# A change to a kernel

A Trainium2 kernel in Tile for eight cores. Each change is traced through the code before it is run; then its result is given, and at the end why.

## The inputs

From the reference program:

~~~python
D_MODEL = 1024
BATCH = 1
SEQ = 512
DEPTH = 2
D_MIX = D_MODEL
HG_HEADS = 4
HG_DK = 64
HG_DV = 64
HG_QK = HG_HEADS * HG_DK
HG_W = HG_HEADS * HG_DV
GD_HEADS = 4
GD_DK = 128
GD_DV = 128
GD_QK = GD_HEADS * GD_DK
GD_W = GD_HEADS * GD_DV
RG_W = D_MIX - HG_W - GD_W
RG_BLOCKS = 4
RG_BD = RG_W // RG_BLOCKS
RG_C = 8.0
CONV_W = 4
D_FF = 2816
CHUNK = 64
EPS = 1e-6
SPLIT_SIZES = (HG_QK, HG_QK, HG_W, HG_W, GD_QK, GD_QK, GD_W, GD_W, GD_HEADS, GD_HEADS, RG_W, RG_W)
SPLIT_POINTS = tuple(int(p) for p in np.cumsum(SPLIT_SIZES)[:-1])
N_IN = int(sum(SPLIT_SIZES))
kernel_name = 'hybrid_hgrn2_gdn_rglru_macaron'
~~~

The reference program's inputs, by name, type and shape, before any split over the cores:

~~~text
x: bfloat16 [1, 512, 1024]
norm_ffn1: bfloat16 [2, 1024]
ffn1_gate: bfloat16 [2, 1024, 2816]
ffn1_up: bfloat16 [2, 1024, 2816]
ffn1_down: bfloat16 [2, 2816, 1024]
norm_mix: bfloat16 [2, 1024]
w_in: bfloat16 [2, 1024, 3592]
hg_lb: bfloat16 [2, 256]
hg_norm_w: bfloat16 [2, 64]
gd_conv_w: bfloat16 [2, 4, 1536]
gd_a_log: bfloat16 [2, 4]
gd_dt_bias: bfloat16 [2, 4]
gd_norm_w: bfloat16 [2, 128]
rg_conv_w: bfloat16 [2, 4, 256]
rg_conv_b: bfloat16 [2, 256]
rg_wr: bfloat16 [2, 4, 64, 64]
rg_br: bfloat16 [2, 256]
rg_wi: bfloat16 [2, 4, 64, 64]
rg_bi: bfloat16 [2, 256]
rg_lambda: bfloat16 [2, 256]
w_out: bfloat16 [2, 1024, 1024]
norm_ffn2: bfloat16 [2, 1024]
ffn2_gate: bfloat16 [2, 1024, 2816]
ffn2_up: bfloat16 [2, 1024, 2816]
ffn2_down: bfloat16 [2, 2816, 1024]
norm_final: bfloat16 [1024]
~~~

## The kernel

This version passes the check below. Parts that the changes do not touch are left out, as marked.

~~~python
import math
import einops
import ml_dtypes
import numpy as np
import concourse.bass as bass
from concourse import mybir
from concourse.kernels.custom_comms import mesh
A = mybir.AluOpType
F = mybir.ActivationFunctionType
BF = mybir.dt.bfloat16
F32 = mybir.dt.float32
I32 = mybir.dt.int32
G = [list(range(8))]
AB = ("core_a", "core_b")
ALL = ("core_a", "core_b", "hbm")
NEG = -1.0e30
EPS = 1e-6
D, SEQ, DFF = 1024, 512, 352
TS = 256
NH = SEQ // TS
TW = TS // 8
MT = ((0, 128), (128, 128), (256, 96))
class View:
    __slots__ = ("t", "p0", "p1", "idx", "chain")
    def __init__(self, t, p0, p1, idx, chain):
        self.t, self.p0, self.p1, self.idx, self.chain = t, p0, p1, idx, chain
    def _with(self, idx, *step, p0=None, p1=None):
        return View(self.t, self.p0 if p0 is None else p0, self.p1 if p1 is None else p1, idx, self.chain + (step,))
    def __getitem__(self, key):
        k = key if isinstance(key, tuple) else (key,)
        a, b, _ = k[0].indices(self.p1 - self.p0)
        return self._with(self.idx[k[1:]], "__getitem__", (key,), {}, p0=self.p0 + a, p1=self.p0 + b)
    def rearrange(self, pat, **kw):
        lhs, rhs = (s.strip() for s in pat.split("->"))
        assert lhs.startswith("p ") and rhs.startswith("p ")
        return self._with(einops.rearrange(self.idx, f"{lhs[2:]} -> {rhs[2:]}", **kw), "rearrange", (pat,), kw)
    def unsqueeze(self, d):
        return self._with(np.expand_dims(self.idx, d - 1), "unsqueeze", (d,), {})
    def to_broadcast(self, shape):
        return self._with(np.broadcast_to(self.idx, shape[1:]), "to_broadcast", (shape,), {})
    def bitcast(self, dt):
        return self._with(self.idx, "bitcast", (dt,), {})
    @property
    def mask(self):
        m = np.zeros(self.t.size, np.uint8)
        m[self.idx.reshape(-1)] = 1
        return int.from_bytes(np.packbits(m).tobytes(), "big")
    def real(self):
        r = self.t.real
        for m, a, k in self.chain:
            r = getattr(r, m)(*a, **k)
        return r
class LTile:
    def __init__(self, pool, shape, dt, name, tag, bufs):
        self.pool, self.shape, self.dt, self.name, self.tag, self.bufs = pool, list(shape), dt, name, tag or name, bufs
        self.size = int(np.prod(shape[1:]))
        self.acc, self.ops, self.left, self.real, self.lastpe = [], 0, 0, None, None
        pool.order.setdefault(self.tag, []).append(self)
    def __getitem__(self, key):
        return View(self, 0, self.shape[0], np.arange(self.size).reshape(self.shape[1:]), ())[key]
class LPool:
    def __init__(self, pool, psum=False, inorder=()):
        self.pool, self.psum, self.inorder, self.order, self.free = pool, psum, inorder, {}, {}
    def tile(self, shape, dt, name, tag=None, bufs=1):
        return LTile(self, shape, dt, name, tag, bufs)
class Op:
    __slots__ = ("alts", "preds", "succs", "np", "prio", "end", "eng", "opens", "tiles", "i")
LAT = {"SP": 0.3, "CC": 0.35}
class Recorder:
    def __init__(self, nc):
        self.nc, self.ops = nc, []
        self.engs = {"PE": nc.tensor, "ACT": nc.scalar, "DVE": nc.vector, "POOL": nc.gpsimd, "SP": nc.sync}
    def add(self, alts, outs, ins_):
        op = Op()
        op.alts, op.preds, op.succs, op.i = alts, {}, [], len(self.ops)
        acc = [(v, True) for v in outs] + [(v, False) for v in ins_]
        op.tiles = list({id(v.t): v.t for v, _ in acc}.values())
        op.opens = [t for t in op.tiles if t.ops == 0]
        for v, w in acc:
            t, m = v.t, v.mask
            for o, ow, p0, p1, om in t.acc:
                if o is not op and (w or ow) and p0 < v.p1 and v.p0 < p1 and om & m:
                    op.preds[o.i] = o
            if t.pool.psum and w and alts[0][0] == "PE":
                if t.lastpe is not None:
                    op.preds[t.lastpe.i] = t.lastpe
                t.lastpe = op
        for v, w in acc:
            if w and v.p0 == 0 and v.p1 == v.t.shape[0]:
                m = v.mask
                v.t.acc = [a for a in v.t.acc if a[4] & ~m]
            v.t.acc.append((op, w, v.p0, v.p1, v.mask))
        for t in op.tiles:
            t.ops += 1
        self.ops.append(op)
        return op
    def call(self, eng, meth, a, k, cost=None, table=None):
        args = list(a) + list(k.values())
        o = k["out"] if "out" in k else a[0]
        outs = [o] if isinstance(o, View) else []
        ins_ = [x for x in args if isinstance(x, View) and x is not o]
        f = getattr(self.engs[eng], meth)
        def issue():
            f(*[x.real() if isinstance(x, View) else x for x in a],
              **{n: x.real() if isinstance(x, View) else x for n, x in k.items()})
        return (eng, issue, cost if cost is not None else self.cost(eng, meth, o, ins_, k), table), outs, ins_
    @staticmethod
    def cost(eng, meth, o, ins_, k):
        n = max([o.idx.size] + [v.idx.size for v in ins_ if eng != "PE"])
        slow = any(v.t.pool.psum for v in ins_ + [o]) or meth == "scalar_tensor_tensor"
        f32 = any(v.t.dt == F32 for v in ins_ + [o] if v.idx.size > 1)
        if eng == "PE":
            n = o.idx.size
            return 0.012 + n * (0.0016 if f32_in(ins_) else 0.00055)
        if eng == "DVE":
            if meth == "tensor_tensor_scan":
                return 0.07 + n * 0.002
            if meth == "tensor_tensor":
                return 0.07 + n * (0.0005 if not slow and not f32 else 0.00104)
            return 0.07 + n * (0.00104 if slow else 0.0005)
        if eng == "POOL":
            return 0.11 + n * (0.002 if meth == "tensor_tensor" else 0.001)
        return 0.05 + n * 0.00085 + (0.1 if any(isinstance(k.get(q), View) for q in ("scale", "bias")) else 0)
    def run(self):
        ops = self.ops
        for op in ops:
            for q in op.preds.values():
                q.succs.append(op)
            op.np, op.end = len(op.preds), None
        for op in reversed(ops):
            e, c = op.alts[0][0], op.alts[0][2]
            c = sum(c) if e == "CC" else c
            lat = LAT.get(e, 0.2)
            op.prio = c + max([s.prio + (lat if s.alts[0][0] != e or e not in ("PE",) else 0) for s in op.succs], default=0)
            for t in op.tiles:
                t.left = t.ops
        free = {e: 0.0 for e in ("PE", "ACT", "DVE", "POOL", "SP", "CC", "DMA")}
        table = "e"
        ready = [op for op in ops if op.np == 0]
# ... lines 140 to 145 left out
        while ready:
            best = {}
            cands = []
            for op in ready:
                est0 = 0.0
                ok = True
                need = {}
                for t in op.tiles:
                    if t.real is not None:
                        continue
                    key = (id(t.pool), t.tag)
                    if t.tag in t.pool.inorder and t.pool.order[t.tag][opened.get(key, 0)] is not t:
                        ok = False
                        break
                    av = [x for x in slots[key].values() if x is not None]
                    if not av:
                        ok = False
                        break
                    est0 = max(est0, min(av))
                if not ok:
                    continue
                for a in op.alts:
                    e = a[0]
                    est = est0
                    for q in op.preds.values():
                        same = q.eng == e
                        est = max(est, q.end + (0.0 if same and e in ("PE", "SP") else 0.12 if same else LAT.get(q.eng, 0.2)))
                    st = max(est, free[e])
                    c = (sum(a[2]) if e == "CC" else a[2]) + (1.28 if a[3] and a[3] != table else 0)
                    cands.append((e, st, st + c, op, a, est))
                    if e not in best or st < best[e]:
                        best[e] = st
            assert cands, ("stuck", len(order), [(o.i, o.alts[0][0], [(t.name, t.tag, t.real is not None) for t in o.tiles]) for o in ready[:40]], [(k[1], v) for k, v in slots.items() if None in v.values()])
            pick = None
            for e, st, en, op, a, est in cands:
                if st > best[e] + 0.04:
                    continue
                if len(op.alts) > 1 and en > min(x[2] for x in cands if x[3] is op) + 1e-9:
                    continue
                pen = 6.0 if a[3] and a[3] != table else 0.0
                k = (best[e], -(op.prio - pen))
                if pick is None or k < pick[0]:
                    pick = (k, e, st, en, op, a, est)
            if pick is None:
                e, st, en, op, a, est = min(cands, key=lambda x: x[2])
            else:
                _, e, st, en, op, a, est = pick
            if e == "CC":
                d0 = max(st + a[2][0], free["DMA"])
                free["DMA"] = d0 + a[2][1]
                en, free["CC"] = free["DMA"], st + 0.1
            elif e == "SP":
                d0 = max(st + 1.9, free["DMA"])
                free["DMA"] = d0 + a[2]
                en, free["SP"] = free["DMA"], max(st + 0.06, free["DMA"] - 8.0)
            else:
                free[e] = en
            if a[3]:
                table = a[3]
            op.end, op.eng = en, e
            for t in op.tiles:
                key = (id(t.pool), t.tag)
                if t.real is None:
                    s = min((x, b) for b, x in slots[key].items() if x is not None)[1]
                    slots[key][s] = None
                    t.slot = s
                    opened[key] = opened.get(key, 0) + 1
                    t.real = t.pool.pool.tile(t.shape, t.dt, name=t.name, tag=f"{t.tag}.{s}", bufs=1)
                t.left -= 1
                if t.left == 0:
                    slots[key][t.slot] = en + 0.2
            a[1]()
            order.append(op)
            ready.remove(op)
            for s in op.succs:
                s.np -= 1
                if s.np == 0:
                    ready.append(s)
        assert len(order) == len(ops)
        return max(op.end for op in ops)
def f32_in(ins_):
    return all(v.t.dt == F32 for v in ins_)
class Eng:
    def __init__(self, rec, eng):
        self.rec, self.eng = rec, eng
    def __getattr__(self, meth):
        def f(*a, **k):
            alt, o, i = self.rec.call(self.eng, meth, a, k)
            return self.rec.add([alt], o, i)
        return f
def input_shard_spec():
# ... lines 237 to 254 left out
def _consts():
# ... lines 256 to 258 left out
    lv = [((r // (4 * b) == c // (4 * b)) & (r // b > c // b)).astype(np.float32) for b in (1, 4, 16)]
    lv.append(((r >= 64) & (c < 64)).astype(np.float32) + eye)
    bfs = [eye] + lv + [x.T for x in lv[:3]]
    bfs += [np.where(r < c, 0, NEG), np.where(r <= c, 0, NEG)]
    bfs.append(((r // 16 == c // 16) & (r <= c)).astype(np.float32))
    bfs.append(np.ones((128, 128), np.float32))
    bfs.append((r // 16 == np.arange(8)[None, :]).astype(np.float32))
    bfs.append((r // 64 == np.arange(2)[None, :]).astype(np.float32))
    bf = np.concatenate([x.astype(np.float32) for x in bfs], 1).astype(ml_dtypes.bfloat16)
    f = [eye, (r <= c).astype(np.float32), np.ones((128, 128)), np.tile((i % 16 != 0).astype(np.float32), (128, 1))]
    return bf, np.concatenate([x.astype(np.float32) for x in f], 1)
def kernel(tc, ins, outs):
    nc = tc.nc
    rec = Recorder(nc)
    V, P, PE, SY = (Eng(rec, e) for e in ("DVE", "POOL", "PE", "SP"))
    out = outs[0]
# ... lines 275 to 278 left out
    def act(o, i, f=F.Copy, **k):
        alt, ov, iv = rec.call("ACT", "activation", (o, i, f), k, table=None if f in (F.Copy, F.Identity, F.Square) else "l" if f == F.Ln else "e")
        return rec.add([alt], ov, iv)
    def cpy(o, i):
        alts = [rec.call("ACT", "activation", (o, i, F.Copy), {})[0], rec.call("DVE", "tensor_copy", (o, i), {})[0]]
        return rec.add(alts, [o], [i])
    def mul(o, a, b):
        alts = [rec.call(e, "tensor_tensor", (o, a, b, A.mult), {})[0] for e in ("DVE", "POOL")]
        return rec.add(alts, [o], [a, b])
    def sub(o, a, b):
        alts = [rec.call(e, "tensor_tensor", (o, a, b, A.subtract), {})[0] for e in ("DVE", "POOL")]
        return rec.add(alts, [o], [a, b])
    def dma(out, in_, us):
        alt, ov, iv = rec.call("SP", "dma_start", (), dict(out=out, in_=in_), cost=us)
        return rec.add([alt], ov, iv)
    def mesh_op(o, i, cost, **kw):
        def issue():
            mesh.tile_mesh_einops_device(tc, o.real(), i.real(), replica_groups=G, **kw)
        return rec.add([("CC", issue, cost, None)], [o], [i])
    def tt(o, a, b, op):
        return V.tensor_tensor(o, a, b, op)
    def ts(o, a, s1, op0, s2=None, op1=A.bypass):
        if s2 is None:
            return V.tensor_scalar(o, a, s1, None, op0)
        return V.tensor_scalar(o, a, s1, s2, op0, op1)
    def stt(o, a, s, op0, b, op1):
        return V.scalar_tensor_tensor(o, a, s, b, op0, op1)
    with (
# ... lines 307 to 310 left out
    ):
        cp, wp, wk = LPool(cp_), LPool(wp_), LPool(wk_, inorder=("CS", "hs", "Sn", "Sbn"))
        rp = mx = cp
        pp = LPool(pp_, psum=True, inorder=("g", "h", "o"))
        def psf(tag, bufs, shape=(128, 512), dt=F32):
            return pp.tile(list(shape), dt, name=tag, tag=tag, bufs=bufs)
        def psm(shape=(128, 512), dt=F32, tag="g"):
            return psf(tag, 2, shape, dt)
        xin = cp.tile([64, D], BF, name="xin")
# ... lines 320 to 324 left out
        cb = cp.tile([128, cbn.shape[1]], BF, name="cb")
        cf = cp.tile([128, cfn.shape[1]], F32, name="cf")
        dma(out=cb[:], in_=cbd[:], us=1.2)
        cbk = [cb[:, 128 * j:128 * (j + 1)] for j in range(11)]
        idb, lvl, lvlT = cbk[0], cbk[1:5], cbk[5:8]
# ... lines 330 to 332 left out
        nw = cp.tile([128, 7, 8], F32, name="nw")
        nwb = cp.tile([128, 7, 8], BF, name="nwb")
        def load_nw(j, ap):
            dma(out=nwb[:, j, :], in_=ap.rearrange("(k p) -> p k", p=128), us=0.45)
        load_nw(0, ins["norm_ffn1"][0])
        wff = {}
        def load_ffn(name, l):
            wg = wp.tile([128, 8, DFF], BF, name=f"{name}g{l}", tag="ffg", bufs=2)
            wu = wp.tile([128, 8, DFF], BF, name=f"{name}u{l}", tag="ffu", bufs=2)
            wd = wp.tile([128, 3, D], BF, name=f"{name}d{l}", tag="ffd", bufs=2)
# ... lines 343 to 354 left out
        def load_mix(l):
            w = wp.tile([128, 8, 770], BF, name=f"win{l}", tag="win", bufs=2)
# ... lines 357 to 370 left out
            wo = wp.tile([128, D], BF, name=f"wout{l}")
# ... lines 372 to 376 left out
        NPC = 32
        prb = cp.tile([128, 2, NPC], BF, name="prb")
        prm = cp.tile([128, 2, NPC], F32, name="prm")
        V.memset(prb[:], 0.0)
        rgw = cp.tile([128, 2, 2, 32], BF, name="rgw")
        def load_prm(l):
            def ld(r0, n, c0, nco, ap):
                dma(out=prb[r0:r0 + n, l, c0:c0 + nco], in_=ap, us=0.2)
# ... lines 385 to 402 left out
            for r0 in (0, 64) if l else ():
                ld(r0, 64, 23, 1, ins["hg_lb"][0:1, :].rearrange("j c -> c j"))
                ld(r0, 64, 24, 1, ins["hg_lb"][1:2, :].rearrange("j c -> c j"))
            for q, nm in enumerate(("rg_wr", "rg_wi")):
                own = ins[nm][l, 0]
                dma(out=rgw[64:96, l, q, :], in_=own[bass.ds(sh * 32, 32), :], us=0.1)
                dma(out=rgw[96:128, l, q, :], in_=own[bass.ds(32 - sh * 32, 32), :], us=0.1)
        load_mix(0)
        load_nw(1, ins["norm_mix"][0])
        load_prm(0)
        load_nw(2, ins["norm_ffn2"][0])
        load_ffn("ffn2", 0)
        load_mix(1)
        load_prm(1)
        load_nw(3, ins["norm_ffn1"][1])
        load_nw(4, ins["norm_mix"][1])
        load_nw(5, ins["norm_ffn2"][1])
        load_nw(6, ins["norm_final"])
        load_ffn("ffn1", 1)
        load_ffn("ffn2", 1)
        lnb = cp.tile([128, 4], F32, name="lnb")
        V.memset(lnb[:, 0:1], math.log(0.5))
        V.memset(lnb[:, 1:2], -0.5 * math.log(128.0))
        diag = {}
        drv = {}
        def derive(l):
            V.tensor_copy(prm[:, l, :], prb[:, l, :])
            m = prm[:, l, :]
            for q in range(4):
                dg = cp.tile([128, 4, 128], BF, name=f"dg{l}{q}", tag=f"dg{q}", bufs=2)
                for j in range(4):
                    V.tensor_scalar(dg[:, j, :], idb, m[:, 4 * q + j:4 * q + j + 1], None, A.mult)
                diag[l, q] = dg
            d = cp.tile([128, 16], F32, name=f"drv{l}")
            ts(d[:, 0:1], m[:, 17:18], 0.5, A.mult)
            ts(d[:, 1:2], m[:, 18:19], 0.5, A.mult)
            nl = d[:, 2:3]
            stt(nl, m[:, 19:20], -1.0, A.mult, m[:, 19:20], A.min)
            act(nl, nl, F.Exp)
            act(nl, nl, F.Ln, bias=1.0)
            ts(d[:, 3:4], m[:, 19:20], -1.0, A.mult, 0.0, A.max)
            tt(d[:, 3:4], d[:, 3:4], nl, A.add)
            ts(d[:, 3:4], d[:, 3:4], -8.0, A.mult)
            ts(d[:, 4:5], m[:, 20:21], 0.5, A.mult)
            act(d[:, 5:6], m[:, 21:22], F.Exp)
            ts(d[:, 5:6], d[:, 5:6], -1.0, A.mult)
            if l == 0:
                V.memset(d[:, 6:7], 1.0)
            else:
                tt(d[:, 6:7], m[:, 23:24], m[:, 24:25], A.subtract)
                act(d[:, 6:7], d[:, 6:7], F.Tanh, scale=0.5)
                ts(d[:, 6:7], d[:, 6:7], 0.5, A.mult, 0.5, A.add)
            ts(d[:, 7:8], d[:, 6:7], 0.5, A.mult)
            ts(d[:, 8:9], d[:, 6:7], -0.5, A.mult, 1.0, A.add)
            ts(d[:, 9:10], d[:, 6:7], -1.0 / 32, A.mult)
            ts(d[:, 10:11], d[:, 6:7], 1.0 / 32, A.mult)
            drv[l] = d
        xT = []
        for h in range(NH):
            xT.append(rp.tile([128, 8, TW], F32, name=f"xT{h}"))
        pst = psf("f", 2, (128, 8, 64), BF)
        for k in range(8):
            PE.transpose(pst[:, k, :], xin[:, k * 128:(k + 1) * 128], idb[0:64, 0:64])
        for h in range(NH):
            V.tensor_copy(xT[h][:], pst[:, :, h * TW:(h + 1) * TW])
        def rsqrt(v, n):
            y = wk.tile([128, n], F32, name="rsy", tag=f"rsy{n}", bufs=2)
            q = wk.tile([128, n], F32, name="rsq", tag=f"rsq{n}", bufs=2)
            yi = y[:].bitcast(I32)
            V.tensor_scalar(yi, v.bitcast(I32), 1, None, A.logical_shift_right)
            V.tensor_scalar(yi, yi, -1.0, float(0x5F3759DF), A.mult, A.add)
            for _ in range(2):
                tt(q[:], y[:], v, A.mult)
                stt(q[:], q[:], -0.5, A.mult, y[:], A.mult)
                stt(y[:], q[:], 1.5, A.add, y[:], A.mult)
            return y
        def normed(h, j, o):
            if j is not None and j not in nwd:
                V.tensor_copy(nw[:, j, :], nwb[:, j, :])
                nwd.add(j)
            sq = wk.tile([128, 8, TW], BF, name="sq", tag=f"sq{h}")
            act(sq[:], xT[h][:], F.Square)
            xw = wk.tile([128, 8, TW], F32, name="xw", tag=f"xw{h}")
            P.tensor_tensor(xw[:], xT[h][:], nw[:, j, :].unsqueeze(2).to_broadcast([128, 8, TW]), A.mult)
            ps = psf("f", 2, (128, TW))
            for k in range(8):
                PE.matmul(ps[:], oneb, sq[:, k, :], start=k == 0, stop=k == 7)
            v = wk.tile([128, TW], F32, name="nv", bufs=2)
            ts(v[:], ps[:], 1.0 / D, A.mult, EPS, A.add)
            y = rsqrt(v[:], TW)
            tt(o, xw[:], y[:].unsqueeze(1).to_broadcast([128, 8, TW]), A.mult)
        nwd = set()
        def gather(h, j):
            mine = wk.tile([128, 8, TW], BF, name="mine", tag=f"mine{h}")
            normed(h, j, mine[:])
            xg = wk.tile([128, 8, 8, TW], BF, name="xg", tag=f"xg{h}")
            mesh_op(xg[:], mine[:], (0.55, 1.46), repeat="R p k f -> S p R k f", stream=f"s{h}")
            return xg
        def scatter_add(h, part, scale):
            d = wk.tile([128, 8 * TW], BF, name="rs", tag=f"rs{h}")
            mesh_op(d[:], part[:], (1.3, 2.91), reduce="R p S k -> S p k", op=A.add, stream=f"s{h}")
            x = xT[h][:].rearrange("p k f -> p (k f)")
            stt(x, d[:], scale, A.mult, x, A.add)
        def evict_part(part, ps, m2):
            o = part[:].rearrange("p s (m f) -> p m s f", f=TW)[:, 2 * m2:2 * m2 + 2, :, :]
            i = ps[:].rearrange("p (m s f) -> p m s f", m=2, f=TW)
            cpy(o, i)
        def ffn(name, l, h, j):
            wg, wu, wd = wff[name, l]
            xg = gather(h, j)
            hh = wk.tile([128, 3, TS], BF, name="hh", tag=f"hh{h}")
            for mi, (m0, mn) in enumerate(MT):
                ps = psf("f", 2)
                for q, w in ((0, wg), (1, wu)):
                    for k in range(8):
                        PE.matmul(ps[:mn, q * TS:(q + 1) * TS], w[:, k, m0:m0 + mn], xg[:, :, k, :], start=k == 0, stop=k == 7)
                th = wk.tile([128, TS], F32, name="th", bufs=3)
                act(th[:mn], ps[:mn, 0:TS], F.Tanh, scale=0.5)
                sg = wk.tile([128, TS], F32, name="sg", bufs=2)
                stt(sg[:mn], th[:mn], 1.0, A.add, ps[:mn, 0:TS], A.mult)
                tt(hh[:mn, mi, :], sg[:mn], ps[:mn, TS:], A.mult)
            part = wk.tile([128, 8, 8 * TW], BF, name="part", tag=f"part{h}", bufs=1)
            for m2 in range(4):
                ps = psf("f", 2)
                for q in range(2):
                    m = 2 * m2 + q
                    for kt, (m0, mn) in enumerate(MT):
                        PE.matmul(ps[:, q * TS:(q + 1) * TS], wd[:mn, kt, m * 128:(m + 1) * 128], hh[:mn, kt, :], start=kt == 0, stop=kt == 2)
                evict_part(part, ps, m2)
            scatter_add(h, part, 0.25)
        pad = {}
        carry = {}
        LNI = []
        XD = mx.tile([128, 16, 8, 16], F32, name="XD")
        ED = mx.tile([128, 16, 8, 16], BF, name="ED")
        for h in range(NH):
            LNI.append(mx.tile([128, 520], F32, name=f"LNI{h}"))
            V.memset(LNI[h][:], 1.0)
        P.memset(XD[:], NEG)
        P.memset(ED[:], 0.0)
        R = slice(64, 96)
        def mixer(l, h, xg):
            if l not in drv:
                derive(l)
            w, m, d = win[l], prm[:, l, :], drv[l]
            t0 = h * TS
            def sb(nm, shape, dt=F32, bufs=1, tag=None):
                return wk.tile(list(shape), dt, name=nm, tag=f"{tag or nm}_{h}", bufs=bufs)
            if h == 0:
                for q in range(4):
                    pd = mx.tile([128, 3 + SEQ], BF, name=f"pd{q}", tag=f"pd{q}", bufs=1)
                    V.memset(pd[:, 0:3], 0.0)
                    pad[q] = pd
            LN = LNI[h]
            def proj(c0, n, ps):
                for k in range(8):
                    PE.matmul(ps, w[:, k, c0:c0 + n], xg[:, :, k, :], start=k == 0, stop=k == 7)
            def conv_in(q, c0, n, r0):
                tg = "h" if q == 3 else "g"
                ps = psm((128, TS), tag=tg)
                proj(c0, n, ps[r0:r0 + n])
                cpy(pad[q][r0:r0 + n, 3 + t0:3 + t0 + TS], ps[r0:r0 + n])
                pc = psm((128, TS), tag=tg)
                for jj in range(4):
                    PE.matmul(pc[r0:r0 + n], diag[l, q][r0:r0 + n, jj, r0:r0 + n], pad[q][r0:r0 + n, t0 + jj:t0 + jj + TS],
                              start=jj == 0, stop=jj == 3)
                return pc
            def silu2(ps, nm):
                th = wk.tile([128, TS], F32, name="thm", bufs=2)
                act(th[:], ps[:], F.Tanh, scale=0.5)
                o = sb(nm, [128, TS], BF)
                stt(o[:], th[:], 1.0, A.add, ps[:], A.mult)
                return o
            sk = silu2(conv_in(1, 128, 128, 0), "sk")
            sqr = silu2(conv_in(0, 0, 128, 0), "sqr")
            pss = psm((128, 4))
            for q, s in enumerate((sk, sqr)):
                s2 = sb("s2", [128, TS], BF)
                mul(s2[:], s[:], s[:])
                for c in range(2):
                    PE.matmul(pss[:, 2 * q + c:2 * q + c + 1], s2[:, c * 128:(c + 1) * 128], oneb[:, 0:1], start=True, stop=True)
            ts(LN[:, 512:516], pss[:], 4 * EPS, A.add)
            ph = psm((128, 2, 128), tag="h")
# ... lines 586 to 591 left out
            act(tqf[:], ph[:], F.Tanh, scale=0.5)
            qs = sb("qs", [128, 128], BF)
            stt(qs[:], tqf[:, 0, :], 1.0, A.add, ph[:, 0, :], A.mult)
            ts(LN[:, 0:128], tqf[:, 1, :], d[:, 7:8], A.mult, d[:, 8:9], A.add)
            ts(LN[:, 128:256], tqf[:, 1, :], d[:, 9:10], A.mult, d[:, 10:11], A.add)
# ... lines 597 to 608 left out
            na = sb("na", [128, 4])
            stt(na[:], bz[:], -1.0, A.mult, bz[:], A.min)
            act(na[:], na[:], F.Exp)
            ts(LN[:, 516:520], na[:], 1.0, A.add)
# ... lines 613 to 616 left out
            for q in range(2):
                PE.matmul(pg[R, q * TS:(q + 1) * TS], rgw[64:128, l, q, :], xc[64:128], start=True, stop=True)
            tr = sb("tr", [128, TS])
            act(tr[R], pg[R, 0:TS], F.Tanh, scale=0.5, bias=d[R, 0:1])
# ... lines 621 to 658 left out
            for q in range(2):
                for c in range(2):
                    col = ei[:, (0, 8)[q] + c:(0, 8)[q] + c + 1]
                    PE.matmul(pb[:, 2 * q + c, :], col.to_broadcast([128, 128]), idf, start=True, stop=False)
                    PE.matmul(pb[:, 2 * q + c, :], idb, (negs, negi)[q], start=False, stop=True)
            pq = psm((128, 2, 128))
            for c in range(2):
                PE.matmul(pq[:, c, :], ei[:, 8 + c:9 + c].to_broadcast([128, 128]), idf, start=True, stop=True)
            eq = sb("eq", [128, TS], BF)
            act(eq[:], pq[:].rearrange("p a b -> p (a b)"), F.Exp)
            qe = sb("qe", [128, TS], BF)
            tt(qe[:], sqr[:], eq[:], A.mult)
            ee = sb("ee", [128, 4, 128], BF)
            for q in range(2):
# ... lines 673 to 677 left out
            for c in range(2):
                cs = slice(c * 128, (c + 1) * 128)
                PE.matmul(pA[:, c, :], sk[:, cs], sk[:, cs], start=True, stop=True)
                PE.matmul(pA[:, 2 + c, :], sk[:, cs], sqr[:, cs], start=True, stop=True)
            nat = sb("nat", [128, 2, 128], BF)
            stt(nat[:], pA[:, 0:2, :], -1.0, A.mult, ee[:, 0:2, :], A.mult)
            sct = sb("sct", [128, 2, 128], BF)
            tt(sct[:], pA[:, 2:4, :], ee[:, 2:4, :], A.mult)
            ptk = psm((128, 4, 128), BF)
            for c in range(2):
                PE.transpose(ptk[:, c, :], sk[:, c * 128:(c + 1) * 128], idb)
                PE.transpose(ptk[:, 2 + c, :], sv[:, c * 128:(c + 1) * 128], idb)
            kbe = sb("kbe", [128, 2, 128], BF)
            kl = sb("kl", [128, 2, 128], BF)
# ... lines 692 to 696 left out
            def bc(mk):
                return mk.unsqueeze(1).to_broadcast([128, 2, 128])
            def mm2(pairs):
                ps = psm((128, 2, 128))
                for c in range(2):
                    for i, (a, b) in enumerate(pairs):
                        PE.matmul(ps[:, c, :], a if a is idb else a[:, c, :], b if b is idb else b[:, c, :],
                                  start=i == 0, stop=i == len(pairs) - 1)
                return ps
            def t2(nm, bufs=1):
                return sb(nm, [128, 2, 128], BF, bufs)
            T = TTr = None
            for st in range(3):
                pP = mm2([(nat, T if st else idb)])
                Pm = t2("Pm")
                tt(Pm[:], pP[:], bc(lvl[st]), A.mult)
                PT = t2("PT")
                if st == 0:
                    P.tensor_tensor(PT[:], nat[:], bc(lvlT[st]), A.mult)
                else:
                    tt(PT[:], mm2([(T, nat)])[:], bc(lvlT[st]), A.mult)
                pZ = mm2([(Pm, TTr if st else idb), (idb, TTr if st else idb)])
                ZT = t2("ZT")
                cpy(ZT[:], pZ[:])
                pW = mm2([(PT, Pm), (idb, idb)])
                W = t2("W")
                cpy(W[:], pW[:])
                pT = mm2([(ZT, W)])
                T = t2("T", 2)
                cpy(T[:], pT[:])
                pTT = mm2([(W, ZT)])
                TTr = t2("TT", 2)
                cpy(TTr[:], pTT[:])
            pP = mm2([(nat, T), (idb, idb)])
            Pm = t2("Pm")
            tt(Pm[:], pP[:], bc(lvl[3]), A.mult)
            pTT = mm2([(Pm, TTr)])
            TTr = t2("TT", 2)
            cpy(TTr[:], pTT[:])
            pw = mm2([(kbe, TTr)])
            nwt = t2("nwt")
            act(nwt[:], pw[:], scale=-1.0)
            Ob = [psf("o", 2, (128, 384)) for _ in range(2)]
            O = [x[:, 0:128] for x in Ob]
            OO = Ob[0][0:64, 128:384]
            for c in range(2):
                cs = slice(c * 128, (c + 1) * 128)
                first = h == 0 and c == 0
                pv = psm((128, 128))
                PE.matmul(pv[:], TTr[:, c, :], bv[:, c, :], start=True, stop=first)
                if not first:
                    Sf, Sb = carry["gd"]
                    PE.matmul(pv[:], nwt[:, c, :], Sb[:], start=False, stop=True)
                vn = sb("vn", [128, 128], BF, 2)
                cpy(vn[:], pv[:])
                for o, vs in ((O[c][0:64, :], slice(0, 64)), (OO[:, cs], slice(64, 128))):
                    if not first:
                        PE.matmul(o, Sb[:, vs], qe[:, cs], start=True, stop=False)
                    PE.matmul(o, vn[:, vs], sct[:, c, :], start=first, stop=True)
                if not (h == NH - 1 and c == 1):
                    pS = psm((128, 128))
                    PE.matmul(pS[:], kl[:, c, :], vn[:], start=True, stop=True)
                    Sn = wk.tile([128, 128], F32, name="Sn", bufs=2)
                    if first:
                        V.tensor_copy(Sn[:], pS[:])
                    else:
                        stt(Sn[:], Sf[:], ex[:, 4 + c:5 + c], A.mult, pS[:], A.add)
                    Sbn = wk.tile([128, 128], BF, name="Sbn", bufs=2)
                    act(Sbn[:], Sn[:])
                    carry["gd"] = (Sn, Sbn)
            vexp = sb("vexp", [128, 2, 8, 64], BF)
            for c in range(2):
                P.tensor_tensor(vexp[:, c], iv[:, c, :].unsqueeze(1).to_broadcast([128, 8, 64]),
                                bdcol.unsqueeze(2).to_broadcast([128, 8, 64]), A.mult)
            L = sb("L", [128, 8, 16])
            L2 = L[:].rearrange("p a b -> p (a b)")
            V.tensor_tensor_scan(L2, rst[:, 0:128], lno[:, 0:128], 0.0, A.mult, A.add)
            Lp = sb("Lp", [128, 8, 16])
            tt(Lp[:].rearrange("p a b -> p (a b)"), L2, lno[:, 128:256], A.subtract)
            for jp in range(8):
                n = 2 * jp + 2
                sub(XD[:, 2 * jp:n, :, 0:n],
                    L[:, :, 2 * jp:n].rearrange("p b t -> p t b").unsqueeze(3).to_broadcast([128, 2, 8, n]),
                    Lp[:, :, 0:n].unsqueeze(1).to_broadcast([128, 2, 8, n]))
            for g4 in range(4):
                n = 4 * g4 + 4
                act(ED[:, 4 * g4:n, :, 0:n], XD[:, 4 * g4:n, :, 0:n], F.Exp)
            kd = sb("kd", [128, 8, 16])
            tt(kd[:], L[:, :, 15:16].to_broadcast([128, 8, 16]), Lp[:], A.subtract)
            kt = sb("kt", [128, 128], BF)
            act(kt[:], kd[:].rearrange("p a b -> p (a b)"), F.Exp)
            eL = sb("eL", [128, 8, 16])
            act(eL[:], L[:], F.Exp)
            qt = sb("qt", [128, 8, 16], BF)
            tt(qt[:].rearrange("p a b -> p (a b)"), qs[:], eL[:].rearrange("p a b -> p (a b)"), A.mult)
            pf = sb("pf", [128, 2, 8])
            V.tensor_tensor_scan(pf[:, 1, :], onef[:, 0:8], L[:, :, 15], 0.0, A.mult, A.add)
            tt(pf[:, 0, :], pf[:, 1, :], L[:, :, 15], A.subtract)
            act(pf[:], pf[:], F.Exp)
            qh = sb("qh", [128, 8, 16], BF)
            P.tensor_tensor(qh[:], qt[:], pf[:, 0, :].unsqueeze(2).to_broadcast([128, 8, 16]), A.mult)
            sch = sb("sch", [128, 2, 128], BF)
            for c in range(2):
                hp = slice(64 * c, 64 * c + 64)
                psh = psm((128, 8, 16), tag="h")
                for t in range(16):
                    PE.matmul(psh[:, :, t], ED[hp, t, :, :].rearrange("p a b -> p (a b)"),
                              qs[hp].rearrange("p (b t) -> p b t", t=16)[:, :, t], start=True, stop=True)
                tt(sch[:, c, :], psh[:].rearrange("p b t -> p (b t)"), bdc, A.mult)
            pkt = psm((128, 128), BF, tag="h")
            PE.transpose(pkt[:], kt[:], idb)
            ktt = sb("ktt", [128, 2, 64], BF)
            cpy(ktt[:].rearrange("p c d -> p (c d)"), pkt[:])
            pkv = psm((128, 8, 64), tag="h")
            for c in range(2):
                PE.matmul(pkv[64 * c:64 * c + 64].rearrange("p a b -> p (a b)"), ktt[:, c, :],
                          vexp[:, c].rearrange("p a b -> p (a b)"), start=True, stop=True)
            Sl = sb("Sl", [128, 8, 64])
            V.tensor_copy(Sl[:, 0, :], pkv[:, 0, :])
            for b in range(1, 8):
                stt(Sl[:, b, :], Sl[:, b - 1, :], eL[:, b, 15:16], A.mult, pkv[:, b, :], A.add)
            Slb = sb("Slb", [128, 7, 64], BF)
            act(Slb[:], Sl[:, 0:7, :])
            CS = wk.tile([128, 64], F32, name="CS", bufs=2)
            if h == 0:
                V.memset(CS[0:64], 0.0)
                V.tensor_copy(CS[64:128], Sl[0:64, 7, :])
            else:
                pCS, pat, pSl = carry["hg"]
                stt(CS[0:64], pCS[64:128], pat[64:128, 1, 7:8], A.mult, pSl[64:128, 7, :], A.add)
                stt(CS[64:128], CS[0:64], pf[0:64, 1, 7:8], A.mult, Sl[0:64, 7, :], A.add)
            carry["hg"] = (CS, pf, Sl)
            CSb = sb("CSb", [128, 64], BF)
            P.tensor_copy(CSb[:], CS[:])
            for c in range(2):
                hp = slice(64 * c, 64 * c + 64)
                PE.matmul(O[c][64:128, :], iv[:, c, :], sch[:, c, :], start=True, stop=False)
                for b in range(1, 8):
                    PE.matmul(O[c][64:128, 16 * b:16 * b + 16], Slb[hp, b - 1, :], qt[hp, b, :], start=False, stop=False)
                PE.matmul(O[c][64:128, :], CSb[hp], qh[hp].rearrange("p a b -> p (a b)"), start=False, stop=True)
            pz = psm((128, TS), tag="h")
            proj(384, 128, pz[:])
            tz = sb("tz", [128, TS], tag="ia")
            act(tz[:], pz[:], F.Tanh, scale=0.5)
            zz = sb("zz", [128, TS], tag="tr")
            stt(zz[:], tz[:], 1.0, A.add, pz[:], A.mult)
            g2 = sb("g2", [128, TS], tag="tw")
            act(g2[R], pz[R], F.Square)
            gs = sb("gs", [128, TS], tag="em")
            act(gs[R], pz[R])
            P.tensor_scalar(g2[R], g2[R], 0.044715, 1.0, A.mult, A.add)
            P.tensor_tensor(g2[R], g2[R], gs[R], A.mult)
            act(g2[R], g2[R], F.Tanh, scale=math.sqrt(2.0 / math.pi))
            stt(g2[R], g2[R], 1.0, A.add, gs[R], A.mult)
            sw = sb("sw", [128, TS], tag="yy")
            act(sw[R], lno[R, 256:512], F.Exp, scale=0.5)
            stt(ti[R], ti[R], 1.0, A.add, xc[R], A.mult)
            bx = sb("bx", [128, TS])
            stt(bx[R], sw[R], 0.5, A.mult, ti[R], A.mult)
            hs = wk.tile([128, TS], F32, name="hs", bufs=2)
            V.tensor_tensor_scan(hs[R], aa[R], bx[R], 0.0 if h == 0 else carry["rg"][R, TS - 1:TS], A.mult, A.add)
# ... lines 858 to 860 left out
            for c in range(2):
                act(s1[:, c * 128:(c + 1) * 128], O[c], F.Square)
            act(s3[:], OO, F.Square)
            pn = psm((128, 2, 2))
            for c in range(2):
                cs = slice(c * 128, (c + 1) * 128)
                PE.matmul(pn[:, c, :], s1[:, cs], half, start=True, stop=False)
                PE.matmul(pn[:, c, 0:1], s3[:, cs], oneb[0:64, 0:1], start=False, stop=True)
            hv = sb("hv", [128, 4])
            ts(hv[:, 0:2], pn[:, :, 0], 1.0 / 128, A.mult, EPS, A.add)
# ... lines 871 to 873 left out
            for c in range(2):
                cs = slice(c * 128, (c + 1) * 128)
                PE.matmul(prs[0:64, cs], hr[:, c:c + 1].to_broadcast([128, 64]), idf, start=True, stop=True)
                PE.matmul(prs[64:128, cs], hr[:, 2 + c:3 + c].to_broadcast([128, 64]), idf, start=True, stop=True)
            tt(zz[:], zz[:], prs[:], A.mult)
            y = sb("y", [128, TS], BF)
            for c in range(2):
                cs = slice(c * 128, (c + 1) * 128)
                stt(y[:, cs], O[c], d[:, 4:5], A.mult, zz[:, cs], A.mult)
            stt(y[R], hs[R], 0.5, A.mult, g2[R], A.mult)
            part = wk.tile([128, 8, 8 * TW], BF, name="part", tag=f"part{h}", bufs=1)
            for m2 in range(4):
                ps = psf("f", 2)
                for q in range(2):
                    mm = 2 * m2 + q
                    PE.matmul(ps[:, q * TS:(q + 1) * TS], wout[l][:, mm * 128:(mm + 1) * 128], y[:], start=True, stop=True)
                evict_part(part, ps, m2)
            scatter_add(h, part, 1.0)
        def final(h):
            fo = wk.tile([128, 8, TW], BF, name="fo")
            normed(h, 6, fo[:])
            po = psf("f", 2, (128, 2, 128), BF)
            for j in range(2):
                PE.transpose(po[:, j, :], fo[:, 4 * j:4 * j + 4, :].rearrange("p k f -> p (k f)"), idb)
            fr = wk.tile([128, 256], BF, name="fr", bufs=2)
            cpy(fr[:], po[:].rearrange("p j c -> p (j c)"))
            fg = wk.tile([128, 8, 256], BF, name="fg", tag=f"xg{h}")
            mesh_op(fg[:], fr[:], (0.55, 1.46), repeat="R p f -> S p R f", stream=f"s{h}")
            dst = out[0, h * TS:(h + 1) * TS, :].rearrange("(r t) (j q c) -> j q t r c", t=TW, j=2, c=128)
            for j in range(2):
                for q in range(4):
                    dma(out=dst[j, q], in_=fg[q * TW:(q + 1) * TW, :, j * 128:(j + 1) * 128], us=0.4)
        def hot(l, h):
            if 1:
                mixer(l, h, pre.pop((l, h)))
        def head(l, h):
            if 1:
                pre[l, h] = gather(h, 3 * l + 1)
        pre = {}
        for h in range(NH):
            ffn("ffn1", 0, h, 0)
            head(0, h)
        hot(0, 0)
        ffn("ffn2", 0, 0, 2)
        ffn("ffn1", 1, 0, 3)
        head(1, 0)
        hot(0, 1)
        ffn("ffn2", 0, 1, 2)
        ffn("ffn1", 1, 1, 3)
        head(1, 1)
        hot(1, 0)
        ffn("ffn2", 1, 0, 5)
        final(0)
        hot(1, 1)
        ffn("ffn2", 1, 1, 5)
        final(1)
        E = mybir.EngineType
        with tc.manual_schedule(engines={E.PE, E.Activation, E.DVE, E.SP}):
            rec.run()
~~~

## The check

Each version is built for the chip and then run in the instruction-level simulator with its race detector on. The run must end, and the outputs must be finite and agree with the reference within bounds. A version can fail by a data race, a semaphore race, a deadlock, NaN or inf, wrong values, a read of memory that it has not written, or a refusal by the build. The simulator fills memory that was never written with NaN and refuses most reads of bytes that still belong to an earlier tile. Tile gives a tile its slot at its first write; tiles of one tag take their slots in the order in which the code first writes them, while other ready work may be reordered; a deadlock over slots is found when the kernel is built. The race detector takes semaphore waits and drains, with what follows from them, as order. Queue order serves between TensorE's matmuls and transposes, except in the row-tile case below; on another engine it does not order a compute instruction's write after an earlier compute instruction's read, whatever the distance. It also counts as data races, when nothing orders them, two engines on one PSUM bank and 32-partition quadrant, reads included; two matmuls from different row tiles of one tiling mode into one bank and quadrant; and two Pool instructions in which different Q7 cores both read or both write the same 16 partitions, the cores being counted from each operand's start partition. A wait on an engine's compute instruction covers its earlier compute instructions. Most reads of SBUF or PSUM bytes last written under another tensor's name are refused, padding included.

## Change 1, to the kernel above

~~~diff
--- before.py
+++ after.py
@@ -468,13 +468,7 @@
         def rsqrt(v, n):
             y = wk.tile([128, n], F32, name="rsy", tag=f"rsy{n}", bufs=2)
             q = wk.tile([128, n], F32, name="rsq", tag=f"rsq{n}", bufs=2)
-            yi = y[:].bitcast(I32)
-            V.tensor_scalar(yi, v.bitcast(I32), 1, None, A.logical_shift_right)
-            V.tensor_scalar(yi, yi, -1.0, float(0x5F3759DF), A.mult, A.add)
-            for _ in range(2):
-                tt(q[:], y[:], v, A.mult)
-                stt(q[:], q[:], -0.5, A.mult, y[:], A.mult)
-                stt(y[:], q[:], 1.5, A.add, y[:], A.mult)
+            P.tensor_scalar(y[:], v, -0.5, None, A.pow)
             return y
         def normed(h, j, o):
             if j is not None and j not in nwd:
~~~

### Trace

1. One hunk, inside `rsqrt`. It removes the `bitcast(I32)` view, two `V.tensor_scalar` integer-seed ops and two Newton trips of three DVE ops each. It adds `P.tensor_scalar(y[:], v, -0.5, None, A.pow)`. Touched: tags `rsy{n}` (still written), `rsq{n}` (still declared, no longer written) and the source `v`. No PSUM bank, DMA or mesh stream is touched.

2. Callers. `normed` calls `rsqrt(v[:], TW)` with `v = wk.tile([128, TW], F32, name="nv", bufs=2)`, TW = 256 // 8 = 32, so both operands are [128, 32] F32 in SBUF. It runs for each gather and each final. The mixer call lies in left-out lines 871-873. The neighbouring `hv = sb("hv", [128, 4])` comes from `wk`, and `hr[:, 3:4]` is used later, so `hr` has four columns. The source there looks like `hv`, also SBUF F32, but the line itself is not printed.

3. Is the operand legal for Pool? The Trainium skill states that GPSIMD cannot access PSUM. In `normed`, `ps` is read by `ts(v[:], ps[:], 1.0 / D, A.mult, EPS, A.add)`, which stays on DVE; Pool reads only the SBUF result. The argument order (out, in, scalar, None, op) is that of `V.tensor_scalar(dg[:, j, :], idb, ..., None, A.mult)`, and Pool already issues `tensor_scalar` on `g2[R]` with immediates. Whether Pool takes `pow` is not stated by the skill. Nothing printed forbids it, so a build refusal remains a residual risk.

4. The unwritten tile `q`. `LTile.__init__` appends it to `pool.order["rsq32"]`, but no View of it reaches `add`. It is in no `op.tiles`, so `t.pool.pool.tile(...)` is never called for it. Could its entry in `order` block others? Only tags in `inorder` consult that list: `CS`, `hs`, `Sn`, `Sbn` on `wk`. `rsq32` is not among them. The slot table setup is in left-out lines of `run`; a spare key there opens nothing.

5. Recorder edges. `call` takes `o = a[0]`, the `y` view, and `ins_ = [v]`. In `normed` the trip is: DVE `ts` writes `v`; Pool reads `v` and writes `y`; DVE `tt(o, xw[:], y[:]...)` reads `y`. `add` finds the overlap of `v` and then of `y`, giving pred edges both ways across engines. Removing eight DVE ops removes only same-engine waits inside the chain; the entry wait on `v` and the exit wait on `y` become cross-engine waits that Tile derives from tile accesses. The first trip (h=0, j=0), a middle one (j=3) and the last (j=6) have the same shape.

6. Pool neighbours. `P.tensor_tensor(xw[:], ...)` writes another tile, and the new op does not read it. Could different Q7 cores write the same bytes of `y`? Every writer of an `rsy` slot starts at partition 0 over 128 partitions, so core k always has 16k..16k+15. The ops on `R = slice(64, 96)` touch `g2`, under other tags, but they start at partition 64, so against the new op, which starts at 0, different Q7 cores write the same 16 partitions, and that pair needs order. No conflicting pair appears among the writers of `y`.

7. Slots. Pool is absent from `manual_schedule(engines={E.PE, E.Activation, E.DVE, E.SP})`. Can its free order cross with DVE's fixed order over `rsy32.0` and `rsy32.1`? Each such slot has its writer on Pool, fed by a DVE `v` and drained by the DVE `tt`. The recorder hands a slot on only once `t.left == 0`, so the earlier `tt` is already issued before the next writer. Waits therefore point backwards in recorded order. `nv` is freed by the Pool op, and `rsy` by the `tt`; neither needs a later `nv`. Successive gathers of one h are chained through `xT[h]` and `scatter_add`. The same structure held with DVE as writer, minus `rsq`.

8. Values. `v = sum/1024 + 1e-6`, and the printed two `hv` columns get `1.0 / 128` and EPS over sums of squares, so the base is positive. pow(v, -0.5) is 1/sqrt(v), what the seed plus Newton approximated; for v = 1 it gives 1. Neither zero base nor negative base arises in the printed lines. `y` is fully written before reading: all n columns, 128 partitions.

9. Weighing. No order is lost, no slot cycle forms, the unused `q` is inert and the result is at least as accurate. The riskiest new access is Pool's read of `v` and its use of `pow`; the read closes by the SBUF tile `nv`/`hv` and the tracked edge, while `pow` on Pool rests on the build accepting it. The forecast is a pass, with refusal as the main alternative.

Verdict before the run: it passes the check (chance of passing: 80 in 100).

### Result

The version was refused by the build.

~~~text
AssertionError: tensor_scalar on nc.gpsimd: op0=pow and op1=bypass must each be one of bypass, add, subtract, mult, max, min, is_equal, is_gt, is_ge, is_le, is_lt, the Pool engine's TENSOR_SCALAR op set (neuron-cc: NCC_IXCG966 "Instruction engine check failed (Pool)"; a bit-vector op pair is a Vector-engine-only form there, NCC_IBIR766). not_equal and the bit-vector ops run on nc.vector.tensor_scalar; divide, pow, mod and abs_max on neither engine's tensor_scalar
~~~

## Trying a fix

The message names `tensor_scalar` on nc.gpsimd with op0=pow and op1=bypass. The bypass comes from the single-scalar form and is in the listed Pool set; pow is not. The one line that the change added, `P.tensor_scalar(y[:], v, -0.5, None, A.pow)`, brings this about at its first recorded call. The message's end puts pow on neither engine's tensor_scalar, so moving the line to `V` would not help. Trace step 3 left this open as a risk. A repair that keeps the change's aim has to supply v to the power -0.5 without the integer seed and Newton trips. The Trainium skill assigns transcendentals to ScalarE, and `derive` already uses Ln and Exp through `act`. So exp(-0.5 * ln(v)) fits, with `q` holding the logarithm. No other printed line uses pow.

~~~diff
--- before.py
+++ after.py
@@ -469,5 +469,6 @@
             y = wk.tile([128, n], F32, name="rsy", tag=f"rsy{n}", bufs=2)
             q = wk.tile([128, n], F32, name="rsq", tag=f"rsq{n}", bufs=2)
-            P.tensor_scalar(y[:], v, -0.5, None, A.pow)
+            act(q[:], v, F.Ln)
+            act(y[:], q[:], F.Exp, scale=-0.5)
             return y
         def normed(h, j, o):
~~~

Ln and Exp are functions that the kernel already issues through `act`, so the refusal goes. The printed bases are at least 1e-6, so the logarithm is finite, and both tiles are fully written before they are read. `q` takes the same `rsq` slots as in the passing version, so space does not grow. The new risks are the changed order that the recorder picks because of table penalties, and table error, which is small beside bf16 outputs. A pass is likely. Chance of passing: 86 in 100.

The patched version passed the check.

The run confirms that the chain Ln, then Exp with scale -0.5, builds and passes; the patched version was not run on a chip. It cures the fault: the refused instruction is gone. It gives up the move to Pool and the single op, but keeps the removal of the seed and Newton trips. The cause says "at its first recorded call", but recording only stores the call; the refusal comes when it is issued in `rec.run()`. The mixer's call of `rsqrt` lies in the left-out lines 871-873, which also hide what fills the last two columns of `hv`, so for that call a positive base rests on the passing run and not on printed code.

## Why change 1 failed

The rule that decides the case comes from the message: an engine's `tensor_scalar` takes only the ops of its set, and power is outside the set on Pool and on Vector alike. The kernel before the change stayed inside the rule. Its seed ran on Vector as a logical shift followed by mult and add, and its Newton trips used mult and add.

On a chip. The build refuses this version, so no program exists and nothing reaches a chip.

The trace in hindsight. Step 3 visited the right place and weighed it too lightly. It wrote "Nothing printed forbids it", and kept refusal only as a residual risk. Its precedents covered the argument order and immediates, not the op: `P.tensor_scalar(g2[R], g2[R], 0.044715, 1.0, A.mult, A.add)` uses mult and add. No printed line of the kernel before the change used pow. That was a warning rather than proof; the op list itself appears only in the message.

Step 9 called the result "at least as accurate" without any precision figure for Pool's pow, and that form never ran. Step 7 leaned on "The same structure held with DVE as writer", although the writer had moved to an engine outside `manual_schedule`. The patched version puts the writer on ScalarE, which is inside it, so no run shown tested a Pool writer of `rsy32`.

To carry over. When a change moves arithmetic to another engine or brings in a new ALU op, check that op against the allowed set of that engine and that instruction form; earlier calls of the same method with mult and add prove nothing about pow.
